# A change to a kernel

A Trainium2 kernel in raw Bass. Each change is traced through the code before it is run; then its result is given, and at the end why.

## The inputs

From the reference program:

~~~python
D_MODEL = 1024
BATCH = 1
SEQ = 1024
DEPTH = 1
RWKV_HEADS = 8
RWKV_HEAD_DIM = 64
RWKV_DIM = RWKV_HEADS * RWKV_HEAD_DIM
DECAY_LORA = 64
ICLR_LORA = 64
GATE_LORA = 128
RWKV_GN_EPS = 64e-5
FOX_HEADS = 8
FOX_HEAD_DIM = 64
FOX_DIM = FOX_HEADS * FOX_HEAD_DIM
Q_BLOCK = 128
SSM_HEADS = 16
SSM_HEAD_DIM = 64
SSM_DIM = SSM_HEADS * SSM_HEAD_DIM
SSM_GROUPS = 2
SSM_STATE = 128
CONV_WIDTH = 4
SSD_CHUNK = 128
SSM_CONV_DIM = SSM_DIM + 2 * SSM_GROUPS * SSM_STATE
NORM_EPS = 1e-5
N_BRANCHES = 3
RWKV_COLS = 3 * RWKV_DIM + DECAY_LORA + ICLR_LORA + GATE_LORA
FOX_COLS = 3 * FOX_DIM + FOX_HEADS
SSM_COLS = SSM_DIM + SSM_CONV_DIM + SSM_HEADS
GATE_COLS = N_BRANCHES * D_MODEL
OFF_FOX = RWKV_COLS
OFF_SSM = OFF_FOX + FOX_COLS
OFF_GATE = OFF_SSM + SSM_COLS
IN_COLS = OFF_GATE + GATE_COLS
N_EXPERTS = 32
N_EXPERT_GROUPS = 4
EXPERTS_PER_GROUP = N_EXPERTS // N_EXPERT_GROUPS
TOP_K = 2
D_EXPERT = 512
DISPATCH_BLOCK = 128
DEEPNORM_ALPHA = (2 * DEPTH) ** 0.25
~~~

The reference program's inputs, by name, type and shape:

~~~text
x: float32 [1, 1024, 1024]
w_in: float32 [1, 1024, 8984]
rwkv_mu: float32 [1, 1792]
rwkv_w0: float32 [1, 512]
rwkv_w_up: float32 [1, 64, 512]
rwkv_a0: float32 [1, 512]
rwkv_a_up: float32 [1, 64, 512]
rwkv_g_up: float32 [1, 128, 512]
rwkv_k_k: float32 [1, 512]
rwkv_k_a: float32 [1, 512]
rwkv_r_k: float32 [1, 512]
rwkv_gn_g: float32 [1, 512]
rwkv_gn_b: float32 [1, 512]
fox_f_bias: float32 [1, 8]
ssm_conv_w: float32 [1, 4, 1536]
ssm_conv_b: float32 [1, 1536]
ssm_dt_bias: float32 [1, 16]
ssm_a_log: float32 [1, 16]
ssm_d: float32 [1, 16]
ssm_norm_g: float32 [1, 1024]
gate_bias: float32 [1, 3, 1024]
w_br_rwkv: float32 [1, 512, 1024]
w_br_fox: float32 [1, 512, 1024]
w_br_ssm: float32 [1, 1024, 1024]
w_out: float32 [1, 1024, 1024]
ln1_g: float32 [1, 1024]
ln1_b: float32 [1, 1024]
router_w: float32 [1024, 32]
router_bias: float32 [32]
exp_w_gate: float32 [1, 32, 1024, 512]
exp_w_up: float32 [1, 32, 1024, 512]
exp_w_down: float32 [1, 32, 512, 1024]
ln2_g: float32 [1, 1024]
ln2_b: float32 [1, 1024]
~~~

## The kernel

This version passes the check below. Parts that the changes do not touch are left out, as marked.

~~~python
from contextlib import ExitStack
import numpy as np
import concourse.bass as bass
from concourse import mybir
F32 = mybir.dt.float32
F32R = mybir.dt.float32r
BF16 = mybir.dt.bfloat16
I32 = mybir.dt.int32
U32 = mybir.dt.uint32
ALU = mybir.AluOpType
ACT = mybir.ActivationFunctionType
AX = mybir.AxisListType
P = 128
D = 1024
T = 1024
KD = D // P
NT = T // P
HALF = 512
RH, HD = 8, 64
RT = RH * HD // P
FH = 8
SH, SG, SN = 16, 2, 128
ST = SH * HD // P
NCONV = 12
TAPS = 4
E, EG, EPG = 32, 4, 8
DE = 512
# ... lines 28 to 40 left out
GATES_IN_SI = [3 * KD - 2, 3 * KD - 1]
GATES_IN_RI, GATES_IN_RC, GATE_IN_FA, GATE_IN_RO = [KD + 5, KD + 6], [KD + 7], KD + 4, KD + 3
# ... lines 43 to 78 left out
    def __init__(self, eng, sem, per_round=0):
        self.eng, self.sem, self.n, self.base, self.per_round = eng, sem, 0, 0, per_round
# ... lines 81 to 89 left out
class Space:
# ... lines 91 to 102 left out
    def sb(self, name, shape, dt=F32):
        return self.ctx.enter_context(self.nc.sbuf_tensor(f"{self.stage}_sb_{name}", shape, dt))
    def ps(self, name, shape, dt=F32):
        return self.ctx.enter_context(self.nc.psum_tensor(f"{self.stage}_ps_{name}", shape, dt))
    def sem(self, name):
        self.sems.append(self.nc.alloc_semaphore(f"{self.stage}_{name}"))
        return self.sems[-1]
# ... lines 110 to 126 left out
def project_parts(nc, out, w, x, halves=(0, 1)):
    for half in halves:
        at = slice(half * HALF, (half + 1) * HALF)
        for k in range(KD):
            last = times(nc, out[:, half, :], (w[0][:, k, :], w[1][:, k, :]), (x[0][:, k, at], x[1][:, k, at]), k == 0,
                         k == KD - 1)
    return last
def split(eng, high, low, full, rounded, count, done, stood):
    eng.sem_inc(stood, 1)
    eng.tensor_copy(high, full).then_inc(rounded, 1)
    wait_apart(eng, rounded, count, stood)
    eng.tensor_tensor(low, full, high, ALU.subtract).then_inc(done, 1)
# ... lines 139 to 141 left out
        self.high, self.low = [k.next_high, s.sb("w_high", [P, KD, P], F32R)], [k.next_low, s.sb("w_low", [P, KD, P], F32R)]
        self.loaded, self.rounded, self.ready, self.stood = (s.sem(n) for n in (
            "w_loaded", "w_rounded", "w_ready", "w_stood"))
# ... lines 145 to 165 left out
        self.high, self.low = [k.next_high, s.sb("w_high", [P, KD, P], F32R)], [k.next_low, s.sb("w_low", [P, KD, P], F32R)]
        self.loaded, self.rounded, self.ready, self.stood = (s.sem(n) for n in (
            "w_loaded", "w_rounded", "w_ready", "w_stood"))
# ... lines 169 to 193 left out
        self.high, self.low = ([t[:, b * self.HK:(b + 1) * self.HK, :] for b in range(2)] for t in (k.next_high, k.next_low))
        self.loaded, self.rounded, self.ready, self.stood = (s.sem(n) for n in (
            "w_loaded", "w_rounded", "w_ready", "w_stood"))
# ... lines 197 to 211 left out
def rwkv_inputs(nc, k):
    with Space(nc, "ri") as s:
# ... lines 214 to 246 left out
        first_rounded, first_ready = s.sem("first_rounded"), s.sem("first_ready")
# ... lines 248 to 726 left out
def rwkv_chunks(nc, k):
    with Space(nc, "rc") as s:
# ... lines 729 to 752 left out
        zeroed, stood, s_summed = [s.sem(f"zeroed{b}") for b in range(2)], s.sem("stood"), s.sem("s_summed")
        def rows(m, at):
            return slice(2 * m * BLK + at * BLK, 2 * m * BLK + at * BLK + BLK)
        def side(n):
# ... lines 757 to 772 left out
        with s.block() as block:
            @block.sync
            def _(sp):
                def step(front, back):
                    if front is None:
                        return
                    c, b, early = front
# ... lines 780 to 805 left out
            def _(pe):
                mm = nc.tensor.matmul
                def fill(c, lo, hi):
                    first = isinstance(c, int) and c == 0
# ... lines 810 to 821 left out
                def products(front, back, n):
                    c, b, early = front
# ... lines 824 to 836 left out
                def level(front, n):
                    c, b, early = front
# ... lines 839 to 871 left out
                def through(back, n):
                    c, b, first = back
# ... lines 874 to 939 left out
            def _(dve):
# ... lines 941 to 946 left out
                def step(front, back):
                    if front is not None:
                        c, b, early = front
# ... lines 950 to 976 left out
            def _(act):
                copy = nc.scalar.copy
# ... lines 979 to 991 left out
                def level(front, n):
                    c, b, early = front
# ... lines 994 to 1008 left out
                def keep_gate(c):
# ... lines 1010 to 1013 left out
                    nc.scalar.activation(gate, ps_g[:, :, :].rearrange("p a b -> p (a b)"), ACT.Sigmoid,
                                         bias=col(k, "gate_bias", g)).then_inc(gate_kept, 1)
# ... lines 1016 to 1035 left out
def rwkv_merge(nc, k):
    with Space(nc, "ro") as s:
# ... lines 1038 to 1041 left out
        high_o, low_o = (s.sb(f"{n}_o", [P, RT, T], F32R) for n in ("high", "low"))
        w_b = s.sb("w_b", [P, RT, P])
        high_b, low_b = ([s.sb(f"{m}_b{b}", [P, RT, P], F32R) for b in range(2)] for m in ("high", "low"))
        gate = [k.room[:, KD + b, :] for b in range(2)]
        w = k.merged[:, KD - 1, :].rearrange("p (a c) -> p a c", a=KD)
        w_in, w_rounded, w_stood, w_ready = (s.sem(n) for n in ("w_in", "w_rounded", "w_stood", "w_ready"))
# ... lines 1048 to 1063 left out
        with s.block() as block:
# ... lines 1065 to 1101 left out
            def _(pool):
                pool.wait_ge(ahead_in, 16)
                split(pool, k.next_high[:, :, :], k.next_low[:, :, :], w[:, :, :], w_rounded, 1, w_ready, w_stood)
                for i in range(KD):
# ... lines 1106 to 1109 left out
                    if i == 2:
                        pool.wait_ge(w_in, 16)
# ... lines 1112 to 1115 left out
            def _(pe):
                def means(i):
                    if i >= 1:
                        pe.wait_ge(centered, i)
                    both(ps_m[0], mat(k, "head_ones"), k.rwkv_oT[:, i, :]).then_inc(summed, 1)
# ... lines 1121 to 1144 left out
                for i in range(KD):
# ... lines 1146 to 1150 left out
                    for half in range(2):
                        q = slice(half * HALF, (half + 1) * HALF)
                        for c in range(RT):
                            if i == 0 and half == 0:
                                pe.wait_ge(o_ready, c + 1)
# ... lines 1156 to 1161 left out
            def _(act):
                act.wait_ge(eps_set, 1)
                def round_o(i):
                    act.wait_ge(gated, i + 1)
                    nc.scalar.copy(high_o[:, i, :], k.rwkv_oT[:, i, :]).then_inc(o_rounded, 1)
# ... lines 1167 to 1190 left out
            def _(dve):
# ... lines 1192 to 1199 left out
                def remain(i):
                    dve.wait_ge(o_rounded, i + 1)
                    nc.vector.tensor_tensor(low_o[:, i, :], k.rwkv_oT[:, i, :], high_o[:, i, :], ALU.subtract).then_inc(o_ready, 1)
                center(0)
                for i in range(RT):
# ... lines 1205 to 1215 left out
                    nc.vector.tensor_tensor(k.rwkv_oT[:, i, :], yn[:, :], flat(ps_g), ALU.mult).then_inc(gated, 1)
# ... lines 1217 to 1226 left out
                for half, ready, done in ((0, (half_done, 1), half_merged), (1, (b_done, KD), merged)):
                    q = slice(half * HALF, (half + 1) * HALF)
                    dve.wait_ge(*ready)
# ... lines 1230 to 1249 stand in the diff
        ps_s = s.ps("s", [P, 2, HALF])
# ... lines 1251 to 1257 stand in the diff
            s.sem(n) for n in ("a_ready", "dt_ready", "cums_ready", "grown", "tok_done", "tok_copied", "row_ready",
                               "end_done", "dec_arg", "dec_ready"))
        x = (k.x_high, k.x_low)
        (v_loaded, small_loaded, cleared, bias_in, projected, small_done, v_done, copied, v_copied, raw_done,
         log_done, last, c_ready, c_stored) = (s.sem(n) for n in (
             "v_loaded", "small_loaded", "cleared", "bias_in", "projected", "small_done", "v_done", "copied", "v_copied",
             "raw_done", "log_done", "last", "c_ready", "c_stored"))
        w = SplitWeights(s, projected, k)
        pairs = FH * HD * 2 // P // 2
        with s.block() as block:
            @block.sync
            def _(sp):
                w.start(sp)
                sp.dma_start(w_small[:, :, :], k.w_small).then_inc(small_loaded, 16)
                sp.wait_ge(cleared, 2)
                sp.dma_start(bias[fs, :], k.f_bias).then_inc(bias_in, 16)
                sp.dma_start(bias[ds, :], k.dt_bias).then_inc(bias_in, 16)
# ... lines 1275 to 1277 left out
                def store(t, b):
                    sp.wait_ge(parted, t + 3)
# ... lines 1280 to 1302 left out
            def _(pe):
                pe.sem_inc(projected, 2)
                for i in range(pairs):
                    for b in range(2):
                        pe.wait_ge(parted, 2 * i + b + 1)
# ... lines 1308 to 1314 stand in the diff
                    for q in range(NT):
# ... lines 1316 to 1332 left out
            def _(act):
# ... lines 1334 to 1342 left out
                nc.scalar.activation(ln[:, :], ln[:, :], ACT.Ln, bias=1.0).then_inc(log_done, 1)
# ... lines 1344 to 1351 left out
                for n in range(NT):
                    act.wait_ge(v_done, n + 1)
                    nc.scalar.copy(k.fox_v[:, n, :], ps_v[n % 2][:, :]).then_inc(v_copied, 1)
# ... lines 1355 to 1357 left out
                act.wait_ge(dec_ready, 2)
# ... lines 1359 to 1365 stand in the diff
                    if t in (4, 6):
                        at = slice((t - 4) // 2 * KD // 2, (t - 2) // 2 * KD // 2)
                        pool.wait_ge(v_loaded, 16)
                        split(pool, high_v[:, at, :], low_v[:, at, :], w_v[:, at, :], rounded, t // 2, v_ready, stood)
# ... lines 1370 to 1372 left out
            def _(dve):
                v = nc.vector
                link = Chain(dve, last)
# ... lines 1376 to 1381 stand in the diff
                    dve.wait_ge(stored[n % 2], 32 * (n // 2) + 32)
                    v.scalar_tensor_tensor(qk_low[n % 2][:, :], ps[n % 2][:, :, :].rearrange("p a b -> p (a b)"),
                                           HD ** -0.5 if n < pairs else 1.0, qk_high[n % 2][:, :], ALU.mult, ALU.subtract
                                           ).then_inc(parted, 1)
                link(v.memset(carry[:, :], 1.0))
                link(v.memset(carry[ds, :].rearrange("p (c t) -> p c t", t=P)[:, :, 0:1], 0.0))
                dve.wait_ge(bias_in, 48)
# ... lines 1389 to 1395 stand in the diff
                v.scalar_tensor_tensor(dt, raw[ds, :], 0.0, ln[ds, :], ALU.max, ALU.add).then_inc(dt_ready, 1)
                dve.wait_ge(dt_ready, 1)
                dve.wait_ge(a_ready, 1)
                link(v.tensor_scalar(raw[ds, :], dt, a_exp[ds, :], -1.0, ALU.mult, ALU.mult))
                v.tensor_tensor_scan(sums[ds, :], carry[ds, :], raw[ds, :], 0.0, ALU.mult, ALU.add).then_inc(cums_ready, 1)
                keep_low(1)
                link(v.tensor_scalar(raw[fs, :], raw[fs, :], 0.0, None, ALU.min))
                link(v.tensor_tensor(raw[fs, :], raw[fs, :], ln[fs, :], ALU.subtract))
                v.tensor_tensor_scan(sums[fs, :], carry[fs, :], raw[fs, :], 0.0, ALU.mult, ALU.add).then_inc(c_ready, 1)
# ... lines 1405 to 1418 left out
def fox_attend(nc, k):
    with Space(nc, "fa") as s:
# ... lines 1421 to 1435 left out
        w_in, w_rounded, w_stood, w_ready = (s.sem(n) for n in ("w_in", "w_rounded", "w_stood", "w_ready"))
        loaded = [s.sem(f"loaded{b}") for b in range(2)]
        (consts, v_kept, short_scored, long_scored, short_max, long_max, short_exp, long_exp, short_turned, long_turned_a,
         long_turned_b, short_copied, long_copied_a, long_copied_b, pv_done, inv_ready, o_ready, o_turned, o_copied) = (
             s.sem(n) for n in (
# ... lines 1441 to 1454 stand in the diff
            return isinstance(h, int) and h == 0 and m == 0
        def last(h, m):
            return isinstance(h, int) and h == FH - 1 and m == PAIRS - 1
        with s.block() as block:
# ... lines 1459 to 1477 left out
            def _(pe):
# ... lines 1479 to 1519 left out
                def times_v(h, b, m):
                    n = PAIRS * h + m
                    pe.wait_ge(o_ready, n + 1)
# ... lines 1523 to 1535 left out
                def head(h, b):
                    for m in range(PAIRS):
                        score_long(h, b, m)
                        if m + 1 < PAIRS:
                            score_short(h, b, m + 1)
                        elif not last(h, m):
                            score_short(h + 1, 1 - b, 0)
                        if not first(h, m):
                            times_v(*before(h, b, m))
                        turn_short(h, b, m)
# ... lines 1546 to 1552 stand in the diff
                        pe.wait_ge(o_ready, PAIRS * FH + 1)
                    if i >= 2:
# ... lines 1555 to 1559 left out
            def _(act):
# ... lines 1561 to 1564 left out
                nc.scalar.activation(gate, ps_t[:, :, :].rearrange("p c t -> p (c t)"), ACT.Sigmoid,
                                     bias=col(k, "gate_bias", GATE_IN_FA)).then_inc(gate_kept, 1)
# ... lines 1567 to 1575 left out
                def exp_long(h, b, m):
# ... lines 1577 to 1580 left out
                    for at in (slice(0, HALF), slice(HALF, end)):
                        nc.scalar.activation(p_long[:, at], ps_long[:, at], ACT.Exp, bias=max_long[:, :]).then_inc(long_exp, 1)
                def copy_short(h, b, m):
                    act.wait_ge(short_turned, PAIRS * h + m + 1)
                    nc.scalar.copy(pt_short[:, 0:m + 1, :], ps_u[:, 0:m + 1, :]).then_inc(short_copied, 1)
                def copy_long_b(h, b, m):
                    act.wait_ge(long_turned_b, PAIRS * h + m + 1)
                    nc.scalar.copy(pt_long[:, LONG:NT - m, :], ps_t[:, LONG:NT - m, :]).then_inc(long_copied_b, 1)
                def head(h, b):
                    for m in range(PAIRS):
                        exp_long(h, b, m)
                        if m + 1 < PAIRS:
                            exp_short(h, b, m + 1)
                        elif not last(h, m):
                            exp_short(h + 1, 1 - b, 0)
# ... lines 1596 to 1602 stand in the diff
                    nc.gpsimd.tensor_copy(v_now[b][:, :, 0:HD], k.fox_v[:, :, bass.ts(h, HD)]).then_inc(v_kept, 1)
                keep_v(0, 0)
# ... lines 1605 to 1607 left out
                pool.dma_start(w[:, :, :], k.w_tiles[T_GATE + KD]).then_inc(w_in, 16)
                pool.wait_ge(w_in, 16)
                split(pool, k.next_high[:, :, :], k.next_low[:, :, :], w[:, :, :], w_rounded, 1, w_ready, w_stood)
# ... lines 1611 to 1616 left out
            def _(dve):
# ... lines 1618 to 1622 left out
                v.tensor_scalar(far[:, :], mat(k, "before"), NEG, None, ALU.mult).then_inc(consts, 1)
# ... lines 1624 to 1626 left out
                dve.sem_inc(o_ready, 1)
# ... lines 1628 to 1638 left out
                def scale_o(h, b, m):
                    n, far_one = PAIRS * h + m, NT - 1 - m
                    dve.wait_ge(pv_done, n + 1)
                    dve.wait_ge(o_ready, n + 1)
                    v.reciprocal(inv[:, :], ps_o[:, :, HD]).then_inc(inv_ready, 1)
                    dve.wait_ge(inv_ready, n + 1)
                    v.tensor_tensor(o[:, m:far_one + 1:far_one - m, bass.ts(h, HD)], ps_o[:, :, 0:HD],
                                    inv[:, :].unsqueeze(2).to_broadcast([P, 2, HD]), ALU.mult).then_inc(o_ready, 1)
                def head(h, b):
                    for m in range(PAIRS):
                        reduce_long(h, b, m)
                        if m + 1 < PAIRS:
                            reduce_short(h, b, m + 1)
                        elif not last(h, m):
                            reduce_short(h + 1, 1 - b, 0)
                        if not first(h, m):
# ... lines 1655 to 1661 stand in the diff
                    v.tensor_copy(k.fox_oT[:, :, i * P:(i + 1) * P], ps_t[:, (i % 2) * 4:(i % 2) * 4 + 4, :]
                                  ).then_inc(o_copied, 1)
                dve.wait_ge(o_copied, NT)
def ssm_inputs(nc, k):
    with Space(nc, "si") as s:
        spare = k.mixer_oT.rearrange("p a t -> p (a t)")
        raw = spare[:, 2 * T:3 * T + 8]
# ... lines 1669 to 1685 left out
        with s.block() as block:
# ... lines 1687 to 1723 left out
            def _(act):
# ... lines 1725 to 1728 left out
                def copy_in(t, b):
                    act.wait_ge(projected, t + 3)
                    act.wait_ge(convolved, t + 2)
                    nc.scalar.copy(raw[:, 8:8 + T], ps[b][:, :, :].rearrange("p a b -> p (a b)")).then_inc(copied, 1)
                def body(t, b, turn):
# ... lines 1734 to 1739 left out
                    if turn and isinstance(t, int):
                        act.wait_ge(turned, t + 3)
                        nc.scalar.copy(k.ssm_tok[:, :, bass.ts(t, P)], ps_t[:, :, :]).then_inc(turn_copied, 1)
# ... lines 1743 to 1747 left out
                nc.scalar.activation(out[0][:, :], ps[0][:, :, :].rearrange("p a b -> p (a b)"), ACT.Sigmoid,
                                     bias=col(k, "gate_bias", GATES_IN_SI[0])).then_inc(gate_kept, 1)
# ... lines 1750 to 1772 left out
            def _(dve):
                dve.sem_inc(convolved, 2)
                nc.vector.memset(raw[:, 0:8], 0.0).then_inc(pads, 1)
# ... lines 1776 to 2107 left out
def merge_branch(nc, k, n, made):
    n_c, at, o = RT, n * RT, k.mixer_oT
    with Space(nc, f"mg{n}") as s:
        w_b = s.sb("w_b", [P, RT, P])
        high_b, low_b = ([s.sb(f"{m}_b{b}", [P, RT, P], F32R) for b in range(2)] for m in ("high", "low"))
# ... lines 2113 to 2117 left out
        b_in, b_rounded, b_ready, b_stood, o_rounded, o_ready = (s.sem(m) for m in (
            "b_in", "b_rounded", "b_ready", "b_stood", "o_rounded", "o_ready"))
        g_done, b_done, g_ready, merged, termed, summing, before_in, stored = (s.sem(m) for m in (
# ... lines 2121 to 2134 left out
        with s.block() as block:
# ... lines 2136 to 2166 left out
            def _(pe):
                pe.sem_inc(g_done, 2)
                pe.sem_inc(b_done, 2)
                for r in range(KD // 2):
                    for b in range(2):
# ... lines 2172 to 2175 left out
                        pe.wait_ge(o_ready, n_c)
                        pe.wait_ge(termed, i + 1)
# ... lines 2178 to 2185 left out
            def _(act):
                act.sem_inc(g_ready, 2)
                def sigmoid(i, b):
# ... lines 2189 to 2191 left out
                    act.wait_ge(termed, i + 2)
                    nc.scalar.activation(gate, flat(ps_g[b]), ACT.Sigmoid, bias=col(k, "gate_bias", i + n * KD)
                                         ).then_inc(g_ready, 1)
                for c in range(n_c):
                    nc.scalar.copy(high_o[c], o[:, c, :]).then_inc(o_rounded, 1)
                act.wait_ge(b_in, 16)
                for sem, at in ((before_in, slice(0, 2)), (rest_in, slice(2, KD))):
# ... lines 2199 to 2204 left out
                act.wait_ge(termed, n_own + 2)
# ... lines 2206 to 2208 left out
            def _(dve):
                dve.sem_inc(termed, 2)
                dve.sem_inc(merged, 2)
                for c in range(n_c):
                    dve.wait_ge(o_rounded, c + 1)
                    nc.vector.tensor_tensor(low_o[c], o[:, c, :], high_o[c], ALU.subtract).then_inc(o_ready, 1)
                dve.wait_ge(before_in, 16)
                def term(i, b):
# ... lines 2217 to 2229 left out
                    dve.sem_inc(termed, 1)
# ... lines 2231 to 2235 left out
def merge_ssm(nc, k):
    gates = [k.mixer_oT[:, c, :] for c in range(RT)] + [k.ssm[:, ST + c, :] for c in range(NCONV - ST)]
    with Space(nc, "mg2") as s:
# ... lines 2239 to 2241 left out
        (used, gate_kept, o_rounded, o_ready, termed, summed, before_in) = (s.sem(m) for m in (
            "used", "gate_kept", "o_rounded", "o_ready", "termed", "summed", "before_in"))
        y_gated, y_squared, squares_summed, root_done, inv_done, normed, eps_set = (s.sem(m) for m in (
            "y_gated", "y_squared", "squares_summed", "root_done", "inv_done", "normed", "eps_set"))
        PER = ST // SG
        last, eps = k.ssm[:, ST - 1, :], s.sb("eps", [P, 1])
        made_in, n_own = s.sem("made_in"), KD - len(GATES_IN_SI)
# ... lines 2249 to 2256 stand in the diff
            return p[:, :, :].rearrange("p a b -> p (a b)")
        with s.block() as block:
            @block.sync
            def _(sp):
                w.start(sp)
                for i in range(1, n_own):
                    w.load(sp, k, i, T_GATE + 2 * KD + i)
                for i in range(KD):
# ... lines 2265 to 2271 stand in the diff
                        sp.dma_start(k.w_out_raw[2], k.w_out[:, 4:6, :]).then_inc(k.w_out_in[2], 16)
                    sp.wait_ge(w.ready, n_own + i + 1)
                    sp.dma_start(w.full[:, :, :], k.w_br[i, :, 2 * RT:2 * RT + ST, :]).then_inc(w.loaded, 16)
            @block.gpsimd
            def _(pool):
                for t in range(1, n_own + KD):
# ... lines 2278 to 2280 left out
                nc.gpsimd.tensor_copy(k.first_high, k.merged[:, :, 0:P]).then_inc(first_rounded, 1)
            @block.tensor
            def _(pe):
# ... lines 2284 to 2305 left out
                for i in range(KD):
# ... lines 2307 to 2309 left out
                    else:
                        pe.wait_ge(termed, i - 3)
                    pe.wait_ge(w.ready, t + 2)
                    for half in range(2):
                        q = slice(half * HALF, (half + 1) * HALF)
                        for c in range(ST):
                            if i == 0:
                                pe.wait_ge(o_ready, half * ST + c + 1)
# ... lines 2318 to 2323 left out
            def _(act):
# ... lines 2325 to 2336 left out
                for i in range(n_own):
# ... lines 2338 to 2340 left out
                    if i == n_own - 2:
                        act.wait_ge(half_left, 1)
                        act.wait_ge(normed, PER)
                        for half in range(2):
                            if half == 1:
                                act.wait_ge(used, n_own + 2)
                            for c in range(ST):
                                nc.scalar.copy(k.x_high[:, c, tokens[half]], k.ssm[:, c, tokens[half]]).then_inc(o_rounded, 1)
# ... lines 2349 to 2354 stand in the diff
                nc.vector.scalar_tensor_tensor(last, last, col(k, "ssm_d", ST - 1), flat(k.last_y), ALU.mult, ALU.add).then_inc(taken, 1)
# ... lines 2356 to 2362 left out
                for t in range(PER, ST):
# ... lines 2364 to 2366 left out
                for half in range(2):
                    for c in range(ST):
                        dve.wait_ge(o_rounded, half * ST + c + 1)
                        nc.vector.tensor_tensor(k.x_low[:, c, tokens[half]], k.ssm[:, c, tokens[half]],
                                                k.x_high[:, c, tokens[half]], ALU.subtract).then_inc(o_ready, 1)
                dve.wait_ge(before_in, 16)
                for i in range(KD - 1):
# ... lines 2374 to 2381 left out
                    nc.vector.tensor_tensor(term[b][:, :], gates[i], flat(ps[(n_own + i) % 4]), ALU.mult).then_inc(termed, 1)
                    dve.wait_ge(termed, i + 1)
                    nc.vector.tensor_tensor(k.merged[:, i, :], k.merged[:, i, :], term[b][:, :], ALU.add).then_inc(summed, 1)
                    if i == 2:
                        dve.wait_ge(first_w_rounded, 1)
                        nc.vector.tensor_tensor(k.first_w_low, k.w_out_raw[0], k.first_w_high, ALU.subtract).then_inc(first_w_ready, 1)
# ... lines 2388 to 2390 left out
                for half, ready in ((0, (half_done, 1)), (1, (used, n_own + KD + 2))):
# ... lines 2392 to 2397 left out
                    if half == 0:
                        dve.wait_ge(summed, KD - 1)
                        dve.wait_ge(last_summed, 1)
                        dve.wait_ge(first_rounded, 1)
                        nc.vector.tensor_tensor(k.first_low, k.merged[:, :, 0:P], k.first_high, ALU.subtract).then_inc(first_ready, 1)
                dve.wait_ge(last_summed, 2)
                dve.wait_ge(first_ready, 1)
def layer_norm(nc, dve, link, r, out, ln, mv, stats, sd, halves, stood, aggregated, wait_root):
    v = nc.vector
    link(v.bn_stats(stats[:, 0, :], r[:, 0:HALF]))
    v.bn_stats(stats[:, 1, :], r[:, HALF:D]).then_inc(halves, 1)
    wait_apart(dve, halves, aggregated[2], stood)
# ... lines 2410 to 2415 left out
def choose_experts(nc, k, link, bias, grids, rows, lo, hi):
# ... lines 2417 to 2419 left out
    best, first, second, g_one, g_best = (t[:, 0:n_t * EG] for t in rows)
# ... lines 2421 to 2431 left out
    link(tt(sel, k.aff[:, lo:hi, :], bias[:, :].unsqueeze(1).to_broadcast([P, n_t, E]), ALU.add))
# ... lines 2433 to 2438 left out
    link(tt(by_group(oh1), by_group(oh1), of_group, ALU.mult))
    link(tt(by_group(oh2), by_group(oh2), of_group, ALU.mult))
def out_project(nc, k):
# ... lines 2442 to 2450 stand in the diff
        ln = s.sb("ln", [P, 2, D])
# ... lines 2452 to 2456 left out
        rows = [s.sb(n, [P, NT * EG]) for n in ("best", "first", "second", "g_one", "g_best")]
        picks, IDLE_PRODUCTS = s.sem("picks"), 18
        ps = [s.ps(f"t{b}", [P, 2, HALF]) for b in range(2)]
        ps_t = s.ps("turn", [P, KD, P])
        ps_l = [s.ps(f"l{b}", [P, HALF]) for b in range(2)]
        x_in = [s.sem(f"x_in{b}") for b in range(2)]
        stored = [s.sem(f"stored{b}") for b in range(2)]
        w_in = [*k.w_out_in, s.sem("w_in3")]
        w_rounded, w_ready, high_ready, low_ready = (s.sem(n) for n in ("w_rounded", "w_ready", "high_ready", "low_ready"))
        (ln_in, router_in, projected, mixed, aggregated, root_done, x1_ready, turned, turn_copied,
         logits_done, logits_copied, aff_ready, eps_set, last, halves, stood) = (s.sem(n) for n in (
             "ln_in", "router_in", "projected", "mixed", "aggregated", "root_done", "x1_ready", "turned",
             "turn_copied", "logits_done", "logits_copied", "aff_ready", "eps_set", "last",
             "halves", "stood"))
        x_rows = k.x.rearrange("a (n p) d -> (a n) p d", p=P)
        x1_rows = k.x1_d.rearrange("(n p) d -> n p d", p=P)
        def tiles(eng, body):
            with eng.Fori(0, NT // 2) as i:
                for b in range(2):
                    body(2 * i + b, b)
        with s.block() as block:
            @block.sync
            def _(sp):
                for b in range(2):
                    sp.sem_inc(stored[b], 16)
                sp.dma_start(w_raw[3], k.w_out[:, KD - 2:KD, :]).then_inc(w_in[3], 16)
                for n in range(2):
                    sp.dma_start(ln[:, n, :], k.ln1[n:n + 1, :].partition_broadcast(P)).then_inc(ln_in, 16)
                sp.dma_start(w_r[:, :, :], k.router_w).then_inc(router_in, 16)
                sp.dma_start(b_r[:, :], k.router_b.partition_broadcast(P)).then_inc(router_in, 16)
# ... lines 2487 to 2493 left out
                with sp.Fori(0, NT // 2 - 1) as i:
# ... lines 2495 to 2502 left out
            def _(pool):
                def round_off(t, b):
                    pool.wait_ge(projected, t + 1)
                    nc.gpsimd.tensor_copy(high[b][:, :, :], k.merged[:, :, bass.ts(t, P)]).then_inc(high_ready, 1)
# ... lines 2507 to 2512 left out
            def _(pe):
# ... lines 2514 to 2566 left out
                for n in range(IDLE_PRODUCTS):
                    mm(ps[0][:, n % 2, :], high[1][:, n % KD, :], w_high[n % 4][:, 0, 0:HALF], start=True, stop=True)
# ... lines 2569 to 2571 left out
            def _(act):
                act.sem_inc(turn_copied, 2)
# ... lines 2574 to 2580 stand in the diff
                    act.wait_ge(aggregated, t + 1)
                    nc.scalar.activation(sd[:, :], mv[:, 1:2], ACT.Sqrt, bias=eps[:, :]).then_inc(root_done, 1)
                def out_of_psum(t, b):
                    act.wait_ge(turned, t + 3)
                    act.wait_ge(logits_done, t + 1)
                    nc.scalar.copy(xt[b][:, :, :], ps_t[:, :, :]).then_inc(turn_copied, 1)
                def keep_logits(t, b):
                    act.wait_ge(logits_done, t + 3)
                    nc.scalar.copy(k.aff[:, bass.ds(t, 1), :].rearrange("p a e -> p (a e)"), ps_l[b][:, 0:E]
# ... lines 2590 to 2619 left out
            def _(dve):
# ... lines 2621 to 2625 left out
                def rest(t, b):
                    dve.wait_ge(high_ready, t + 1)
                    dve.wait_ge(projected, t + 1)
                    v.tensor_tensor(low[b][:, :, :], k.merged[:, :, bass.ts(t, P)], high[b][:, :, :], ALU.subtract
                                    ).then_inc(low_ready, 1)
                dve.sem_inc(low_ready, 1)
# ... lines 2632 to 2638 stand in the diff
                    link = Chain(dve, last)
                    link.base = t * 3
# ... lines 2641 to 2671 left out
        both, upto, before, again = (s.sb(n, [P, E * NT]) for n in ("both", "upto", "before", "again"))
# ... lines 2673 to 2742 left out
                mm(ps_rank[:, :, :], mat(k, "before"), by_tile[0], start=True, stop=False)
# ... lines 2744 to 2781 left out
def load_expert(eng, k, e, part, h, to=None):
    to = part if to is None else to
# ... lines 2784 to 2786 left out
def experts(nc, k):
    with Space(nc, "ex") as s:
        high, low = k.high, [s.sb(f"low{n}", [P, KD * DE], F32R) for n in range(3)]
# ... lines 2790 to 2810 left out
        def pairs(eng, body, lo=0, hi=E // 2, first=0):
# ... lines 2812 to 3152 left out
def combine(nc, k):
    with Space(nc, "cb") as s:
# ... lines 3155 to 3168 left out
        with s.block() as block:
# ... lines 3170 to 3219 left out
            def _(dve):
                v = nc.vector
                v.memset(eps[:, :], LN_EPS).then_inc(eps_set, 1)
                def join(t):
# ... lines 3224 to 3231 left out
                    v.tensor_scalar(less[b][:, :], total[b][:, :], -1.0 / D, None, ALU.mult).then_inc(mean_ready, 1)
# ... lines 3233 to 3255 left out
        self.w_fox_v, self.w_small, self.rwkv_w_up, self.rwkv_a_up, self.rwkv_g_up = (
            a["w_fox_v"], a["w_small"], a["rwkv_w_up"], a["rwkv_a_up"], a["rwkv_g_up"])
        self.f_bias, self.dt_bias, self.a_log, self.w_br, self.w_out = (
            a["f_bias"], a["dt_bias"], a["a_log"], a["w_br"], a["w_out"])
# ... lines 3260 to 3263 left out
def trunk(nc, aps, stages=None):
    k = Trunk(aps)
    Space.held = []
    with ExitStack() as ctx:
        def sb(name, shape, dt=F32):
            return ctx.enter_context(nc.sbuf_tensor(name, shape, dt))
# ... lines 3270 to 3277 left out
        early = ctx.enter_context(ExitStack())
        room = early.enter_context(nc.sbuf_tensor("room", [P, NCONV - SG, T], F32))
# ... lines 3280 to 3289 left out
        k.x1_d = scratch("x1_d", (T, D))
        k.y_rows = scratch("y_rows", (2 * T, D))
        def run(*every):
            for stage in every:
                if stages is None or stage.__name__ in stages:
                    stage(nc, k)
        with ExitStack() as mixers:
            def mixer_sb(name, shape, dt=F32):
                return mixers.enter_context(nc.sbuf_tensor(name, shape, dt))
            k.mixer_oT = k.rwkv_oT = k.fox_oT = mixer_sb("mixer_oT", [P, RT, T])[:, :, :]
            k.room = room
            k.bonus, k.gate_in = room[:, 0:RT, :], room[:, RT, :]
            k.x_high, k.x_low = mixer_sb("x_high", [P, KD, T], F32R), mixer_sb("x_low", [P, KD, T], F32R)
            k.next_high, k.next_low = (mixer_sb(n, [P, KD, P], F32R) for n in ("next_high", "next_low"))
            with ExitStack() as rwkv:
                k.gate_out = rwkv.enter_context(nc.semaphore("gate_out"))
                k.slab, k.rwkv_mats, k.decays = (rwkv.enter_context(nc.sbuf_tensor(n, shape, F32)) for n, shape in (
                    ("slab", [P, KD, T]), ("rwkv_mats", [P, N_MATS - RWKV_MATS]),
                    ("decays", [P, RT, NT])))
                run(rwkv_inputs, rwkv_chunks)
            k.merged_out = early.enter_context(nc.semaphore("merged_out"))
            k.merged = room[:, 0:KD, :]
            k.w_out_in = [early.enter_context(nc.semaphore(f"w_out_in{n}")) for n in range(KD // 2 - 1)]
            run(rwkv_merge)
            k.dt_tok, k.cums_tok, k.dec, k.end = (mixer_sb(n, [P, NT, SH]) for n in ("dt_tok", "cums_tok", "dec", "end"))
            k.fox_v = room[:, 0:4, :].rearrange("p a (b c) -> p (a b) c", c=FH * HD)
            run(fox_project, fox_attend, merge_fox)
            ssm_life = ExitStack()
            k.ssm = ssm_life.enter_context(nc.sbuf_tensor("ssm", [P, NCONV, T], F32, side="right"))
            k.ssm_tok = room[:, :, :].rearrange("p a t -> p (a t)").rearrange("p (c d) -> p c d", c=NT)
            with ExitStack() as gating:
                k.ps_z = gating.enter_context(nc.psum_tensor("sm_ps_z", [P, 2, HALF], F32))
                run(ssm_inputs)
                k.ssm_zs, k.ssm_acc = (mixer_sb(n, [P, T]) for n in ("ssm_zs", "ssm_acc"))
                run(ssm_mix)
            ssm_life.close()
            def over_ssm(name, shape, dt=F32):
# ... lines 3327 to 3336 stand in the diff
            k.xb = [landing.enter_context(nc.sbuf_tensor(f"xb{n}", [P, D], F32)) for n in range(2)]
            k.landed = [landing.enter_context(nc.sbuf_tensor(f"landed{n}", [P, KD * DE], F32)) for n in range(3)]
            k.high = [landing.enter_context(nc.sbuf_tensor(f"high{n}", [P, KD * DE], F32R)) for n in range(3)]
            k.landing = [[landing.enter_context(nc.semaphore(f"landing{n}{h}")) for h in range(2)] for n in range(3)]
            k.x_in = [landing.enter_context(nc.semaphore(f"x_in{b}")) for b in range(2)]
            k.over_end = landing.enter_context(nc.sbuf_tensor("over_end", [P, E], F32))
            k.x1_in = [landing.enter_context(nc.semaphore(f"x1_in{n}")) for n in range(3)]
            run(route, experts, overflow_experts, combine)
def lay_out(inputs):
    a = {n: np.asarray(v) for n, v in inputs.items()}
    w_in = a["w_in"][0]
# ... lines 3348 to 3393 left out
~~~

## The check

Each version is built for the chip and then run in the instruction-level simulator with its race detector on. The run must end, and the outputs must be finite and agree with the reference within bounds. A version can fail by a data race, a semaphore race, a deadlock, NaN or inf, wrong values, a read of memory that it has not written, or a refusal by the build. The simulator fills memory that was never written with NaN and refuses most reads of bytes that still belong to an earlier tile. The race detector takes semaphore waits and drains, with what follows from them, as order. Queue order serves between TensorE's matmuls and transposes, except in the row-tile case below; on another engine it does not order a compute instruction's write after an earlier compute instruction's read, whatever the distance. It also counts as data races, when nothing orders them, two engines on one PSUM bank and 32-partition quadrant, reads included; two matmuls from different row tiles of one tiling mode into one bank and quadrant; and two Pool instructions in which different Q7 cores both read or both write the same 16 partitions, the cores being counted from each operand's start partition. A wait on an engine's compute instruction covers its earlier compute instructions. Most reads of SBUF or PSUM bytes last written under another tensor's name are refused, padding included.

## Change 1, to the kernel above

~~~diff
--- before.py
+++ after.py
@@ -1230,20 +1230,21 @@
                     nc.vector.tensor_tensor(k.merged[:, i, q], gate[i % 2][:, q], ps_m[i % 2][:, half, :], ALU.mult).then_inc(done, 1)
                 dve.wait_ge(half_merged, 1)
                 dve.wait_ge(merged, KD)
-DT_AT, SMALL = 32, 48
+DT_AT, SMALL, LOW_AT = 32, 48, 64
 def fox_project(nc, k):
     with Space(nc, "fp") as s:
         w_v = k.mixer_oT.rearrange("p a (b c) -> p (a b) c", c=HALF)
         high_v, low_v = s.sb("high_v", [P, KD, HALF], F32R), s.sb("low_v", [P, KD, HALF], F32R)
         w_small = k.room[:, 5, 0:KD * SMALL].rearrange("p (a b) -> p a b", a=KD)
-        high_small, low_small = (s.sb(f"{n}_small", [P, KD, SMALL], F32R) for n in ("high", "low"))
+        both_small = s.sb("both_small", [P, KD, LOW_AT + SMALL], F32R)
+        high_small, low_small = both_small[:, :, 0:SMALL], both_small[:, :, LOW_AT:]
         qk_high, qk_low = ([s.sb(f"qk_{n}{b}", [P, T], F32R) for b in range(2)] for n in ("high", "low"))
         c_high, c_low = (s.sb(f"c_{n}", [FH, T], F32R) for n in ("high", "low"))
         raw, ab, ln, sums = (k.room[0:SMALL, 6 + n, :] for n in range(4))
         fs, ds = slice(0, FH), slice(DT_AT, SMALL)
         carry, dt = k.room[0:SMALL, 4, :], ab[ds, :]
         bias, a_exp = s.sb("bias", [SMALL, 1]), s.sb("a_exp", [SMALL, 1])
-        last_row = s.sb("last_row", [P, P])
+        last_row = k.room[:, 5, KD * SMALL:KD * SMALL + P]
         qk_d = k.fox_qk.rearrange("n (t two) d s -> n t (two d) s", two=2)
         ps = [s.ps(f"t{b}", [P, 2, HALF]) for b in range(2)]
         ps_v = [s.ps(f"v{b}", [P, HALF]) for b in range(2)]
@@ -1251,7 +1252,7 @@
         ps_tok = ps_s[:, 0, 0:2 * NT * SH].rearrange("p (c h) -> p c h", c=NT)
         ps_end = ps_s[:, 1, 0:NT * SH].rearrange("p (c h) -> p c h", c=NT)
         stored = [s.sem(f"stored{b}") for b in range(2)]
-        parted = s.sem("parted")
+        parted, gap_cleared = s.sem("parted"), s.sem("gap_cleared")
         rounded, v_ready, small_ready, cums_stored, stood = (s.sem(n) for n in (
             "rounded", "v_ready", "small_ready", "cums_stored", "stood"))
         (a_ready, dt_ready, cums_ready, grown, tok_done, tok_copied, row_ready, end_done, dec_arg, dec_ready) = (
@@ -1308,7 +1309,18 @@
                         w.project(nc, k, ps[b], 2 * i + b, b).then_inc(projected, 1)
                         if 2 * i + b == 0:
                             pe.wait_ge(small_ready, 1)
-                            project_parts(nc, ps_s[0:SMALL, :, :], (high_small, low_small), x).then_inc(small_done, 1)
+                            pe.wait_ge(gap_cleared, 1)
+                            for half in range(2):
+                                q = slice(half * HALF, (half + 1) * HALF)
+                                nc.tensor.matmul(ps_s[0:LOW_AT + SMALL, half, :], both_small[:, 0, :], x[0][:, 0, q],
+                                                 start=True, stop=False)
+                                for d in range(KD):
+                                    nc.tensor.matmul(ps_s[0:SMALL, half, :], high_small[:, d, :], x[1][:, d, q],
+                                                     start=False, stop=False)
+                                    if d >= 1:
+                                        m = nc.tensor.matmul(ps_s[0:LOW_AT + SMALL, half, :], both_small[:, d, :], x[0][:, d, q],
+                                                             start=False, stop=d == KD - 1)
+                            m.then_inc(small_done, 1)
                 pe.wait_ge(cums_ready, 1)
                 pe.wait_ge(raw_done, 2)
                 for n, t in ((0, dt), (1, sums[ds, :])):
@@ -1359,7 +1371,7 @@
             @block.gpsimd
             def _(pool):
                 pool.wait_ge(small_loaded, 16)
-                split(pool, high_small[:, :, :], low_small[:, :, :], w_small[:, :, :], rounded, 1, small_ready, stood)
+                split(pool, high_small, low_small, w_small[:, :, :], rounded, 1, small_ready, stood)
                 w.cut(pool, 1, 1)
                 for t in range(2, 2 * pairs):
                     w.cut(pool, t, t % 2)
@@ -1376,6 +1388,7 @@
                 dve.sem_inc(parted, 2)
                 v.memset(bias[:, :], 0.0).then_inc(cleared, 1)
                 v.memset(a_exp[:, :], 0.0).then_inc(cleared, 1)
+                v.memset(both_small[:, :, SMALL:LOW_AT].bitcast(F32), 0.0).then_inc(gap_cleared, 1)
                 v.tensor_copy(last_row[:, :], mat(k, "ident")[:, P - 1:P].to_broadcast([P, P])).then_inc(row_ready, 1)
                 def keep_low(n):
                     dve.wait_ge(copied, n + 1)
@@ -1389,7 +1402,9 @@
                 keep_low(0)
                 dve.wait_ge(small_done, 1)
                 dve.wait_ge(k.merged_out, 16)
-                link(v.tensor_scalar(raw[:, :], ps_s[0:SMALL, :, :].rearrange("p a b -> p (a b)"), bias[:, :], None, ALU.add))
+                link(v.tensor_copy(raw[:, :], ps_s[LOW_AT:LOW_AT + SMALL, :, :].rearrange("p a b -> p (a b)")))
+                link(v.scalar_tensor_tensor(raw[:, :], ps_s[0:SMALL, :, :].rearrange("p a b -> p (a b)"), bias[:, :], raw[:, :],
+                                            ALU.add, ALU.add))
                 link(v.tensor_scalar(ab[:, :], raw[:, :], -1.0, None, ALU.mult))
                 v.tensor_tensor(ab[:, :], ab[:, :], raw[:, :], ALU.min).then_inc(raw_done, 1)
                 dve.wait_ge(log_done, 2)
@@ -1441,14 +1456,9 @@
                  "consts", "v_kept", "short_scored", "long_scored", "short_max", "long_max", "short_exp", "long_exp",
                  "short_turned", "long_turned_a", "long_turned_b", "short_copied", "long_copied_a", "long_copied_b",
                  "pv_done", "inv_ready", "o_ready", "o_turned", "o_copied"))
-        def units(eng, head):
-            head(0, 0)
-            head(1, 1)
-            with eng.Fori(1, FH // 2 - 1) as r:
-                for b in range(2):
-                    head(2 * r + b, b)
-            head(FH - 2, 0)
-            head(FH - 1, 1)
+        def units(head):
+            for h in range(FH):
+                head(h, h % 2)
         def before(h, b, m):
             return (h, b, m - 1) if m >= 1 else (h - 1, 1 - b, PAIRS - 1)
         def first(h, m):
@@ -1546,7 +1556,7 @@
                         turn_long(h, b, m)
                 score_short(0, 0, 0)
                 pe.wait_ge(gate_kept, 1)
-                units(pe, head)
+                units(head)
                 times_v(FH - 1, 1, PAIRS - 1)
                 for i in range(NT):
                     if i == 0:
@@ -1596,7 +1606,7 @@
                         copy_short(h, b, m)
                         copy_long_b(h, b, m)
                 exp_short(0, 0, 0)
-                units(act, head)
+                units(head)
             @block.gpsimd
             def _(pool):
                 def keep_v(h, b):
@@ -1655,7 +1665,7 @@
                             scale_o(*before(h, b, m))
                         copy_long_a(h, b, m)
                 reduce_short(0, 0, 0)
-                units(dve, head)
+                units(head)
                 scale_o(FH - 1, 1, PAIRS - 1)
                 for i in range(NT):
                     dve.wait_ge(o_turned, i + 1)
@@ -2249,8 +2259,8 @@
         half_left = s.sem("half_left")
         silu_done, taken, grow_added = s.sem("silu_done"), s.sem("taken"), s.sem("grow_added")
         half_done, last_termed, last_summed = s.sem("half_done"), s.sem("last_termed"), s.sem("last_summed")
-        first_w_rounded, first_w_ready, first_rounded, first_ready = (s.sem(n) for n in (
-            "first_w_rounded", "first_w_ready", "first_rounded", "first_ready"))
+        first_w_rounded, second_w_rounded, first_w_ready, first_rounded, first_ready = (s.sem(n) for n in (
+            "first_w_rounded", "second_w_rounded", "first_w_ready", "first_rounded", "first_ready"))
         w = SplitWeights(s, used, k)
         tokens = [slice(half * HALF, (half + 1) * HALF) for half in range(2)]
         def flat(p):
@@ -2265,7 +2275,7 @@
                     if i == 0:
                         sp.dma_start(k.w_out_raw[0], k.w_out[:, 0:2, :]).then_inc(k.w_out_in[0], 16)
                     if i == 3:
-                        sp.wait_ge(o_ready, 2 * ST)
+                        sp.wait_ge(termed, 2)
                         sp.dma_start(k.w_out_raw[1], k.w_out[:, 2:4, :]).then_inc(k.w_out_in[1], 16)
                     if i == 5:
                         sp.wait_ge(first_w_ready, 1)
@@ -2349,6 +2359,9 @@
                 act.wait_ge(k.w_out_in[0], 16)
                 act.wait_ge(o_ready, 2 * ST)
                 nc.scalar.copy(k.first_w_high, k.w_out_raw[0]).then_inc(first_w_rounded, 1)
+                act.wait_ge(k.w_out_in[1], 16)
+                nc.scalar.copy(k.second_w_high, k.w_out_raw[1]).then_inc(second_w_rounded, 1)
+                act.wait_ge(second_w_rounded, 1)
             @block.vector
             def _(dve):
                 nc.vector.memset(eps[:, :], NORM_EPS).then_inc(eps_set, 1)
@@ -2442,9 +2455,8 @@
     with Space(nc, "op") as s:
         last_raw = s.sb("w", [P, 2, D])
         w_raw = [*k.w_out_raw, last_raw[:, :, :]]
-        rest_high, rest_low = (s.sb(n, [P, KD - 2, D], F32R) for n in ("w_high", "w_low"))
-        w_high, w_low = ([first] + [rest[:, 2 * n:2 * n + 2, :] for n in range(KD // 2 - 1)] for first, rest in (
-            (k.first_w_high, rest_high), (k.first_w_low, rest_low)))
+        w_high = [k.first_w_high, k.second_w_high] + [s.sb(f"w_high{n}", [P, 2, D], F32R)[:, :, :] for n in (2, 3)]
+        w_low = [k.first_w_low] + [s.sb(f"w_low{n}", [P, 2, D], F32R)[:, :, :] for n in (1, 2, 3)]
         high, low = ([first, s.sb(f"{n}1", [P, KD, P], F32R)] for n, first in (("high", k.first_high), ("low", k.first_low)))
         r = [s.sb(f"r{b}", [P, D]) for b in range(2)]
         x1 = [s.sb(f"x1{b}", [P, D]) for b in range(2)]
@@ -2574,7 +2586,7 @@
                 act.sem_inc(logits_copied, 2)
                 act.sem_inc(logits_done, 2)
                 act.wait_ge(eps_set, 1)
-                for n in range(1, KD // 2):
+                for n in range(2, KD // 2):
                     act.wait_ge(w_in[n], 16)
                     nc.scalar.copy(w_high[n], w_raw[n]).then_inc(w_rounded, 1)
                 def root(t):
@@ -2632,7 +2644,8 @@
                 for n in range(1, KD // 2):
                     if n == KD // 2 - 1:
                         rest(1, 1)
-                    dve.wait_ge(w_rounded, n)
+                    if n >= 2:
+                        dve.wait_ge(w_rounded, n - 1)
                     v.tensor_tensor(w_low[n], w_raw[n], w_high[n], ALU.subtract).then_inc(w_ready, 1)
                 dve.wait_ge(ln_in, 32)
                 def norm(t, b):
@@ -3327,10 +3340,11 @@
                 return early.enter_context(nc.sbuf_tensor(name, shape, dt, side="right"))[:, :, :]
             over_ssm("ssm_gates", [P, NCONV - ST, T])
             k.first_low, k.first_high = (over_ssm(n, [P, KD, P], F32R) for n in ("first_low", "first_high"))
-            w_out_second = over_ssm("w_out_second", [P, 2, T])
-            k.first_w_low, k.first_w_high = (over_ssm(n, [P, 2, T], F32R) for n in ("first_w_low", "first_w_high"))
-            k.w_out_raw = [room[:, KD:KD + 2, :], w_out_second, room[:, KD:KD + 2, :]]
+            k.second_w_high, k.first_w_low, k.first_w_high = (over_ssm(n, [P, 2, T], F32R) for n in (
+                "second_w_high", "first_w_low", "first_w_high"))
+            k.w_out_raw = [room[:, KD:KD + 2, :], k.mixer_oT[:, 0:2, :], room[:, KD:KD + 2, :]]
             run(merge_ssm)
+        k.w_out_raw[1] = early.enter_context(nc.sbuf_tensor("w_out_second", [P, 2, T], F32))[:, :, :]
         run(out_project)
         early.close()
         with ExitStack() as landing:
~~~

### Trace

1. Hunks in order.
- a. `LOW_AT = 64`; `high_small`, `low_small` become columns 0:48 and 64:112 of `both_small` [128, 8, 112] F32R; `last_row` moves to `k.room[:, 5, 384:512]`.
- b. New semaphore `gap_cleared`.
- c. TensorE: `project_parts` replaced by matmuls into `ps_s[0:112]` and `ps_s[0:48]`, both banks.
- d. `split` takes the slices directly.
- e. VectorE memset of `both_small[:, :, 48:64]` as F32.
- f. `raw` formed from `ps_s[64:112]` and `ps_s[0:48]` in two instructions.
- g. `fox_attend`: head loop unrolled on three engines.
- h. `merge_ssm`: new `second_w_rounded`; the second `w_out` load waits on `termed >= 2`; ScalarE copies it to `k.second_w_high`.
- i. `out_project`: separate `w_high`/`w_low` tensors; ScalarE loop from n = 2; `w_rounded` waits shifted.
- j. `trunk`: `w_out_raw[1]` is `k.mixer_oT[:, 0:2, :]` in `merge_ssm`, then a new tensor `w_out_second` for `out_project`.

2. `last_row` (a). `w_small` covers columns 0:384 of row 5 (8 × 48); `last_row` covers 384:512. The DMA into `w_small` and the copy into `last_row` touch disjoint bytes. Row 5 belongs to `k.merged = room[:, 0:KD, :]`, and VectorE writes `last_row` before its `wait_ge(k.merged_out, 16)`. Does a store of `merged` still read row 5? The `w_small` load also writes row 5 with no printed wait on `merged_out`, but which rows that store reads is in lines left out; the question stays open.

3. Accumulation (c). Half 0: the first matmul has `start=True` and M = 112, so it writes quadrants 0 to 3 of bank 0. The Trainium skill, "PSUM — Partial Sum Buffer", states that the first flag clears the bits of the bank on the written quadrants and that any write sets the bits of its columns there. So 512 columns are set on all four quadrants. d = 0 adds high·x_low to partitions 0:48. d = 1 adds high·x_low on 0:48, then both·x_high on 0:112; d = 7 does the same with stop. Result: partitions 0:48 hold high·x_high + high·x_low, 48:64 hold zero, 64:112 hold low·x_high. All contract over 128 rows, so no second row tile is involved. `m` is the last matmul of half 1; matmuls complete in program order according to the Trainium skill, "TensorE: Matmul & The Clock Gate", so `small_done` covers both banks. Whether the builder accepts an F32R stationary operand of 112 columns, or 48 columns at a row step of 112, the Trainium skill does not say.

4. Writers of `both_small` (d, e). Pool writes 0:48 (`rounded`), then 64:112 (`small_ready`); VectorE writes 48:64 (`gap_cleared`). The byte ranges per row are 0–191, 256–447 and 192–255: disjoint. TensorE waits on `small_ready >= 1` and `gap_cleared >= 1`, each incremented once. All 112 columns are written before the first read. The memset comes before any VectorE wait on TensorE, so no cycle forms.

5. Evacuation (f). The copy reads PSUM partitions 64:112 and writes SBUF partitions 0:48, after `small_done`. Both starts are multiples of 32; whether a 48-partition shift of this kind builds rests on builder code that is not printed. The second instruction has one PSUM tensor input, one SBUF input `raw` at partition 0 and pointer scalar `bias` at partition 0: (psum + bias) + raw, the full three-term sum. `link` orders the copy before it. TensorE reuses `ps_s` as `ps_tok` only after `raw_done >= 2`, and VectorE's increment of `raw_done` follows both reads.

6. Unrolling (g). Before: heads 0, 1, then r = 1, 2 giving 2, 3, 4, 5, then 6, 7, with b = h % 2. After: h = 0..7 with b = h % 2. `first` is true only at (0, 0) and `last` only at (7, PAIRS − 1), as before. Wait values `PAIRS * h + m + 1` become constants of the same size. The sequences match trip for trip.

7. Load into `mixer_oT[:, 0:2]` (h, j). `gates[0]` and `gates[1]` are `k.mixer_oT[:, 0, :]` and `[:, 1, :]`. VectorE reads `gates[i]` in the multiply that increments `termed`: i = 0 gives 1, i = 1 gives 2. `sp.wait_ge(termed, 2)` therefore puts the DMA after both reads. Can `termed` reach 2 by then? At i = 3 the sync queue has issued `w_br[0..2]`; terms 0 and 1 need `w_br[0]`, `w_br[1]`, `o_ready` and `before_in`. `before_in`'s issue point is left out; the printed lines show no cycle.

8. ScalarE tail (h). `k.second_w_high` lies over `ssm` rows, in the place where `w_out_second` lay (4 + 1 + 1 rows allocated before it, so it aliases two of the first eight rows). Its write follows `act.wait_ge(o_ready, 2 * ST)`, 16, which covers VectorE's last reads of `k.ssm`; that is the wait removed from the sync queue. The read of `w_out_raw[1]` follows `w_out_in[1] >= 16`. ScalarE has nothing left that `termed` depends on, since `first_w_rounded` is incremented before the new wait. `second_w_high` is written under its own name before `out_project` reads it.

9. `w_rounded` counts (i). ScalarE: n = 2 gives 1, n = 3 gives 2. VectorE: n = 1 no wait, n = 2 waits for 1, n = 3 waits for 2. These agree. `w_ready` still counts 1, 2, 3. TensorE waits on `w_rounded`, if any, are in lines left out.

10. Who writes `w_raw[1]` in `out_project` (i, j)? After `run(merge_ssm)` and the close of `mixers`, the line `k.w_out_raw[1] = early.enter_context(nc.sbuf_tensor("w_out_second", [P, 2, T], F32))` makes a new tensor. `w_raw = [*k.w_out_raw, last_raw]` picks it up. The only load of `k.w_out[:, 2:4, :]` ran in `merge_ssm`, with destination `k.mixer_oT[:, 0:2, :]`. In `out_project` the sync queue loads only `w_raw[3]` among the printed lines, and the diff adds no writer of `w_out_second`. At n = 1 VectorE runs `v.tensor_tensor(w_low[n], w_raw[n], w_high[n], ALU.subtract)`, reading 8 KiB per partition of `w_out_second`. `mixer_oT` was the first allocation in `mixers`, so the new tensor can land on the same addresses and the bytes can hold the right weights. Those bytes were last written under the name `mixer_oT`, and the check refuses most reads of bytes last written under another tensor's name. If the address differs, the bytes belong to some other tensor and the read is refused as well. This occurs on every schedule.

11. Space. `both_small` grows by 512 bytes, `last_row` frees 512; `out_project` drops one 8 KiB high tensor and gains the 8 KiB `w_out_second`. No net growth.

12. Weighing. Steps 3, 4 and 6 to 9 close on printed lines. The open points come earlier in the run but are only possible: a build refusal of the 112-column F32R operand or the partition-shifted copy, and a race on row 5 of `room`. The read in step 10 is certain on the printed lines, so it ranks first. The forecast is a refused read of `w_out_second` at the n = 1 subtraction in `out_project`.

Verdict before the run: it reads memory that it has not written, or goes out of bounds (chance of passing: 17 in 100).

### Result

The version read memory that it had not written, or went out of bounds.

~~~text
RuntimeError: Attempt to read data for sbuf tensor w_out_second (id: 137) accessed memory that's potentially conflicting with
  - mixer_oT (line 3311, 
~~~

## Trying a fix

Step 10 found this fault. The message's reader `w_out_second` (id 137) is `w_raw[1]` at the n = 1 subtraction; the bytes belong to `mixer_oT`, named with line 3311, where the message is cut. The low part must be formed in `merge_ssm`, while `mixer_oT` lives, on spent gate rows.

~~~diff
--- before.py
+++ after.py
@@ -2260,6 +2260,6 @@
         silu_done, taken, grow_added = s.sem("silu_done"), s.sem("taken"), s.sem("grow_added")
         half_done, last_termed, last_summed = s.sem("half_done"), s.sem("last_termed"), s.sem("last_summed")
-        first_w_rounded, second_w_rounded, first_w_ready, first_rounded, first_ready = (s.sem(n) for n in (
-            "first_w_rounded", "second_w_rounded", "first_w_ready", "first_rounded", "first_ready"))
+        first_w_rounded, second_w_rounded, first_w_ready, second_w_ready, first_rounded, first_ready = (s.sem(n) for n in (
+            "first_w_rounded", "second_w_rounded", "first_w_ready", "second_w_ready", "first_rounded", "first_ready"))
         w = SplitWeights(s, used, k)
         tokens = [slice(half * HALF, (half + 1) * HALF) for half in range(2)]
@@ -2416,4 +2416,7 @@
                 dve.wait_ge(last_summed, 2)
                 dve.wait_ge(first_ready, 1)
+                dve.wait_ge(second_w_rounded, 1)
+                nc.vector.tensor_tensor(k.second_w_low, k.w_out_raw[1], k.second_w_high, ALU.subtract).then_inc(second_w_ready, 1)
+                dve.wait_ge(second_w_ready, 1)
 def layer_norm(nc, dve, link, r, out, ln, mv, stats, sd, halves, stood, aggregated, wait_root):
     v = nc.vector
@@ -2457,5 +2460,5 @@
         w_raw = [*k.w_out_raw, last_raw[:, :, :]]
         w_high = [k.first_w_high, k.second_w_high] + [s.sb(f"w_high{n}", [P, 2, D], F32R)[:, :, :] for n in (2, 3)]
-        w_low = [k.first_w_low] + [s.sb(f"w_low{n}", [P, 2, D], F32R)[:, :, :] for n in (1, 2, 3)]
+        w_low = [k.first_w_low, k.second_w_low] + [s.sb(f"w_low{n}", [P, 2, D], F32R)[:, :, :] for n in (2, 3)]
         high, low = ([first, s.sb(f"{n}1", [P, KD, P], F32R)] for n, first in (("high", k.first_high), ("low", k.first_low)))
         r = [s.sb(f"r{b}", [P, D]) for b in range(2)]
@@ -2642,9 +2645,9 @@
                                     ).then_inc(low_ready, 1)
                 dve.sem_inc(low_ready, 1)
-                for n in range(1, KD // 2):
+                dve.sem_inc(w_ready, 1)
+                for n in range(2, KD // 2):
                     if n == KD // 2 - 1:
                         rest(1, 1)
-                    if n >= 2:
-                        dve.wait_ge(w_rounded, n - 1)
+                    dve.wait_ge(w_rounded, n - 1)
                     v.tensor_tensor(w_low[n], w_raw[n], w_high[n], ALU.subtract).then_inc(w_ready, 1)
                 dve.wait_ge(ln_in, 32)
@@ -3339,5 +3342,6 @@
             def over_ssm(name, shape, dt=F32):
                 return early.enter_context(nc.sbuf_tensor(name, shape, dt, side="right"))[:, :, :]
-            over_ssm("ssm_gates", [P, NCONV - ST, T])
+            over_ssm("ssm_gates", [P, NCONV - ST - 2, T])
+            k.second_w_low = over_ssm("second_w_low", [P, 2, T], F32R)
             k.first_low, k.first_high = (over_ssm(n, [P, KD, P], F32R) for n in ("first_low", "first_high"))
             k.second_w_high, k.first_w_low, k.first_w_high = (over_ssm(n, [P, 2, T], F32R) for n in (
@@ -3345,5 +3349,4 @@
             k.w_out_raw = [room[:, KD:KD + 2, :], k.mixer_oT[:, 0:2, :], room[:, KD:KD + 2, :]]
             run(merge_ssm)
-        k.w_out_raw[1] = early.enter_context(nc.sbuf_tensor("w_out_second", [P, 2, T], F32))[:, :, :]
         run(out_project)
         early.close()
~~~

Raw, high and low parts now meet in `merge_ssm` under their own names, and `w_ready` still reaches 3. The overlay stays at 12 rows and `out_project` needs 16 KiB less. The low write waits for `last_summed` 2, after the printed gate reads. One semaphore is added. The remaining risk is a left-out wait on `w_rounded`, a left-out use of `w_raw[1]`, or a race that the refused read hid; these weigh moderately. Chance of passing: 77 in 100.

The patched version passed the check.

The run confirms that the patched version passes this check; it was not run on a chip. The patch cures the fault: raw, high and low parts are formed while `mixer_oT` is allocated, and no printed line of `out_project` reads `w_raw[1]` any more. It gives up the n = 1 subtraction inside `out_project`. Loading `k.w_out[:, 2:4, :]` again into `w_out_second` would also give that tensor a writer of its own, at the price of loading these rows twice; this was not run. So the try says too much with "must be formed in `merge_ssm`".

## Why change 1 failed

The deciding rule is the check's: most reads of SBUF or PSUM bytes last written under another tensor's name are refused, and this one was. Before the change, `w_out_second` was allocated before `run(merge_ssm)`, on the `early` stack, and was itself the destination of the load, so load and read named one tensor that outlived `mixers`.

Harm on a chip is unsettled (not run). An exact overlay on `mixer_oT[:, 0:2, :]` would hold the right weights, but the message gives no offset.

The trace in hindsight. Step 10 decided it. One phrase of step 8 is too wide: `o_ready >= 16` does not cover VectorE's last reads of `k.ssm`, because `gates[4]` to `gates[6]` are rows 8 to 10 of `k.ssm` and are read later, in the multiply that increments `termed`. It covers the subtractions on rows 0 to 7, where step 8 places `k.second_w_high`. The patch writes `second_w_low` on gate rows 8 and 9 only after VectorE's waits on `termed` and on `last_summed` 2.

The failing version was built and ran as far as the refused read, so the build accepted the 112-column F32R operand (step 3) and the copy from partitions 64:112 to 0:48 (step 5). The patch leaves `fox_project` as the change made it, and the patched version passed, so its values and row 5 of `room` (step 2) held in that run too. The count in step 9 also held with `dve.sem_inc(w_ready, 1)` in place of the first increment. Steps 2, 7, 8 and 9 rested partly on left-out lines, so step 12 says too much when it has steps 7 to 9 close on printed lines; step 3 too had left a build question open. Step 8's aliasing of `ssm` rows and step 10's landing address were inferences about the allocator; the message confirms overlap with `mixer_oT` but gives no offset.

To carry over. When data is loaded in one stage and read in the next, check that the tensor named as the load's destination is still allocated and is the tensor the later stage reads. A fresh allocation assigned to the same variable has no writer under its own name until an instruction or a DMA writes it.
